# A change to a kernel

A Trainium2 kernel in raw Bass. Each change is traced through the code before it is run; then its result is given, and at the end why.

## The inputs

From the reference program:

~~~python
D_MODEL = 1024
BATCH = 1
SEQ = 256
DEPTH = 1
HEAD_DIM = 64
GRID_W = 64
NA_HEADS = 8
NA_WIN_ROWS = 8
NA_WIN_COLS = 16
NA_QCOL_BLOCK = 16
NA_KCOL_BLOCK = NA_QCOL_BLOCK + NA_WIN_COLS
DIL_CONFIGS = ((128, 1), (512, 4), (2048, 16))
DIL_HEADS_PER_GROUP = 4
DIL_N_GROUPS = len(DIL_CONFIGS)
DIL_QBLOCK = 64
ROT_DIM = HEAD_DIM // 4
ROPE_THETA = 500000.0
NA_WIDTH = NA_HEADS * HEAD_DIM
DIL_WIDTH = DIL_N_GROUPS * DIL_HEADS_PER_GROUP * HEAD_DIM
DIL_OUT_WIDTH = DIL_HEADS_PER_GROUP * HEAD_DIM
IN_WIDTH = 3 * NA_WIDTH + 3 * DIL_WIDTH + 2 * D_MODEL
PEER_HEADS = 8
PEER_NKEYS = 128
PEER_NEXPERTS = PEER_NKEYS * PEER_NKEYS
PEER_QDIM = 256
PEER_TOPK = 16
PEER_CHUNK = 256
PLE_DIM = 256
RMS_EPS = 1e-6
N_META = 16
EPS = 1e-6
SB_HEADS = 8
SB_HEAD_DIM = D_MODEL // 16
SB_WIDTH = SB_HEADS * SB_HEAD_DIM
SB_BLOCK = 128
GLA_HEADS = 4
GLA_DV = D_MODEL // 8
GLA_DK = GLA_DV // 2
GLA_WIDTH = GLA_HEADS * GLA_DV
GLA_KW = GLA_HEADS * GLA_DK
GLA_GATE_RANK = 16
def setup_inputs(seed=0):
    out = dict(first_inputs(seed))
    for name, value in second_inputs(seed + 1).items():
        if name != "x":
            out[name + "_2"] = value
    return out
def setup_inputs(seed=0):
    import zlib
    import numpy as np
    out = dict(_drawn_inputs(seed))
    spreads = {}
    factors = {'qk_norm_dil': 2.736,
     'norm_ple': 3.172,
     'b_gate_up_2': 2.716,
     'sb_norm_g_2': 9.507,
     'gla_norm_g_2': 16.177,
     'norm2_g_2': 9.083,
     'norm_f_g_2': 8.279}
    for name, (base, spread) in spreads.items():
        noise = np.random.default_rng([zlib.crc32(name.encode()), seed]).standard_normal(out[name].shape)
        drawn = base * np.exp(spread * noise) if base else spread * noise
        out[name] = jnp.asarray(drawn.astype(out[name].dtype))
    for name, factor in factors.items():
        out[name] = (out[name] * factor).astype(out[name].dtype)
    return out
~~~

## The kernel

This version passes the check below. Parts that the changes do not touch are left out, as marked.

~~~python
from contextlib import ExitStack
import numpy as np
import concourse.bass as bass
from concourse import mybir
F32 = mybir.dt.float32
U32 = mybir.dt.uint32
ALU = mybir.AluOpType
ACT = mybir.ActivationFunctionType
AX = mybir.AxisListType
P = 128
D = 1024
DC = D // P
TILES = 2
SEQ = TILES * P
EPS = 1e-6
NEG = -1e30
META = 16
HEAD = 64
NA_HEADS = 8
DIL_GROUPS, DIL_SLOTS = 3, 4
DIL_HEADS = DIL_GROUPS * DIL_SLOTS
GRID_W, GRID_ROWS = 64, SEQ // 64
# ... lines 23 to 29 left out
GLA_HEADS, GLA_DK, GLA_DV = 4, 64, 128
RANK = 16
# ... lines 32 to 34 left out
PEER_HEADS, KEYS, TOPK = 8, 128, 16
SLOTS = PEER_HEADS * TOPK
EXPERTS = KEYS * KEYS
RING = 8
# ... lines 39 to 42 left out
PAIR_HEADS = 2
PICKS = PEER_HEADS // PAIR_HEADS
PICK_ITERS = ITERS // PICKS
WSLOTS = 4
UNIT = 2048
BANKS = 5
OUT_BANK = BANKS
N_IN, N_BRANCH, N_OUT, N_Q1 = 23, 3, 4, 8
N_GATES = 8
ATT_UNITS = 4 + DIL_SLOTS
# ... lines 53 to 64 left out
N_CONST = _at
# ... lines 66 to 76 left out
        half = 1 << (level - 1)
# ... lines 78 to 106 left out
def build(nc, a, out):
    ctx = ExitStack()
    with ctx:
        def sb(name, shape, dt=F32):
            return ctx.enter_context(nc.sbuf_tensor(name, [P, *shape], dt))
        sems = {}
        def sem(name):
            if name not in sems:
                sems[name] = ctx.enter_context(nc.semaphore(name))
            return sems[name]
        ring = sb("ring", [RING, 2 * D])
# ... lines 118 to 121 left out
        X = sb("X", [TILES, D])
        hn = sb("hn", [TILES, D])
        hT = sb("hT", [DC, META + SEQ])
        const = sb("const", [N_CONST])
        gain = sb("gain", [1, D])
        head_gain = sb("head_gain", [2, 512])
        gain_col = sb("gain_col", [3, DC])
# ... lines 129 to 132 left out
        keys1 = sb("keys1", [2, KEYS])
        keys2 = sb("keys2", [PEER_HEADS, KEYS])
        pT = sb("pT", [2, SEQ])
        w_lr = sb("w_lr", [DC, RANK])
        w_gu = sb("w_gu", [GLA_HEADS * GLA_DK])
# ... lines 138 to 147 left out
        amax = sb("amax", [16])
# ... lines 149 to 168 left out
        sig = cut(flat, 7680, TILES, 2 * D)
        na_bias = cut(flat, 11776, NA_HEADS, 6 * GRID_W)
        dil_mask = cut(flat, 14848, TILES, DIL_GROUPS * SEQ)
        meta_x = cut(flat, 0, D)
# ... lines 173 to 175 left out
        qk_gain = cut(work, 6400, 4, HEAD)
# ... lines 177 to 180 left out
        qpT = cut(work, 0, 2 * PEER_HEADS, SEQ)
        tk = {n: cut(pick_tmp, PAIR_HEADS * TOPK * k, PAIR_HEADS, TOPK)
              for k, n in enumerate(("v1", "v2", "i1f", "i2f", "sc", "pos", "pa", "pb", "ia", "ib", "i1", "i2", "exp"))}
        at = len(tk) * PAIR_HEADS * TOPK
# ... lines 185 to 210 left out
        bank = [ctx.enter_context(nc.psum_tensor(f"bank{b}", [P, 512], F32)) for b in range(BANKS + 1)]
        job = {}
# ... lines 213 to 223 left out
        def filled(eng, name):
            b, turn = job[name]
            eng.wait_ge(sem(f"bank_filled{b}"), turn + 1)
            return bank[b]
        def drained(eng, name):
            b, turn = job[name]
            eng.wait_ge(sem(f"bank_drained{b}"), turn + 1)
        def drain_sem(name):
            return sem(f"bank_drained{job[name][0]}"), job[name][1] + 1
# ... lines 233 to 249 left out
        PHASE_TILE = [0, 1, 0, 1]
# ... lines 251 to 279 left out
        for phase in (2, 3):
# ... lines 281 to 292 left out
        def _(pe):
            units = [0]
            def unit():
                n = units[0]
                units[0] += 1
                pe.wait_ge(sem(f"weights_in{n % WSLOTS}"), 16 * (n // WSLOTS + 1))
                return wring[:, n % WSLOTS, :]
            def begun(ins):
                ins.then_inc(sem("unit_begun"), 1)
            def open_bank(name):
                b = place(name)
                n, turn = job[name]
                if turn:
                    pe.wait_ge(sem(f"bank_drained{n}"), turn)
                return b
            def fill(ins, name):
                ins.then_inc(sem(f"bank_filled{job[name][0]}"), 1)
# ... lines 310 to 318 left out
            def norm(name):
                _, _, rows, _, n = norm_place(name)
                pe.wait_ge(sem("rows_normed"), norm_no[name] + 1)
                turn_rows(name, rows, n)
            def to_rows(b, lo, w, cols, n_cols=256, rows=None, first=None):
                m = cols.stop - cols.start
                wv = w.rearrange("p (c n) -> p c n", c=DC)
                for c in range(DC):
                    ins = nc.tensor.matmul(b[0:m, lo:lo + n_cols], hT[:, c, cols], wv[:, c, :],
                                           start=(c == 0), stop=(c == DC - 1))
                    if c == 0 and first:
                        begun(ins)
                return ins
            def to_cols(b, w, cols, first=True, at=0):
                m = cols.stop - cols.start
                wv = w.rearrange("p (c n) -> p c n", c=DC)
                for ct in range(2):
                    for c in range(DC):
                        ins = nc.tensor.matmul(b[:, at + ct * m:at + (ct + 1) * m], wv[:, c, ct * P:(ct + 1) * P],
                                               hT[:, c, cols], start=(c == 0), stop=(c == DC - 1))
                        if first and ct == 0 and c == 0:
                            begun(ins)
# ... lines 341 to 347 stand in the diff
            for t in range(TILES):
                drained(pe, (f"mix{t}", 1))
            def project_in(u):
                w = unit()
                for t in range(TILES):
                    name = ("in", u // 2, t)
                    if u % 2 == 0:
                        open_bank(name)
# ... lines 356 to 367 stand in the diff
            for t in range(TILES):
                drained(pe, (("qkT", t), 4))
            def scores(n):
                t, u = divmod(n, ATT_UNITS)
                q_cols = slice(t * P, (t + 1) * P)
                for i in range(2 if u < 4 else 3):
                    if u < 4:
                        qh, kh = na_head(u, i), NA_HEADS + na_head(u, i)
                    else:
                        qh = 2 * NA_HEADS + i * DIL_SLOTS + u - 4
                        kh = qh + DIL_HEADS
                    if i % 2 == 0:
                        b = open_bank(("score", t, u, i // 2))
                    e = HEAD * (qh % 2)
                    ins = nc.tensor.matmul(b[:, (i % 2) * SEQ:(i % 2 + 1) * SEQ], qkT[e:e + HEAD, qh // 2, q_cols],
# ... lines 383 to 392 stand in the diff
                if n == ATT_UNITS:
                    pe.wait_ge(sem("attn_ready"), 1)
                pt = probT[:, n % 2, :]
                for i in range(2 if u < 4 else 1):
                    blocks = 2 if u < 4 else 6
                    for k in range(blocks):
                        if u < 4:
                            h = na_head(u, i)
                            o, col = acc[:, 0, h * HEAD:(h + 1) * HEAD], h * HEAD
                            p = pt[:, (2 * i + k) * P:(2 * i + k + 1) * P]
                        else:
                            o = acc[:, 1, (u - 4) * HEAD:(u - 3) * HEAD]
                            col = (NA_HEADS + (k // 2) * DIL_SLOTS + u - 4) * HEAD
                            p = pt[:, k * P:(k + 1) * P]
# ... lines 407 to 417 stand in the diff
                turn_rows(("attnT", t), attn[t], P, 6)
            for t in range(TILES):
                drained(pe, (("attnT", t), 1))
            for half in range(2):
                w = unit().rearrange("p (c n) -> p c n", c=4)
                for t in range(TILES):
                    b = open_bank(("na", half, t))
                    for c in range(4):
                        ins = nc.tensor.matmul(b[:, :], hT[:, c, tile_cols[t]], w[:, c, :], start=(c == 0), stop=(c == 3))
                        if c == 0 and t == 0:
                            begun(ins)
                    fill(ins, ("na", half, t))
            w = unit().rearrange("p (c n) -> p c n", c=2)
            for half in range(2):
                for t in range(TILES):
                    b = open_bank(("dil", half, t))
                    for c in range(2):
                        ins = nc.tensor.matmul(b[:, :], hT[:, 4 + c, tile_cols[t]], w[:, c, half * 512:(half + 1) * 512],
                                               start=(c == 0), stop=(c == 1))
                        if c == 0 and t == 0 and half == 0:
                            begun(ins)
                    fill(ins, ("dil", half, t))
            for t in range(TILES):
                pe.wait_ge(sem("merged"), t + 1)
# ... lines 442 to 467 stand in the diff
                    b = open_bank(("key", phase, g, half))
                    for i in range(PAIR_HEADS):
                        h = PAIR_HEADS * g + i
                        e = HEAD * half
                        if phase < 2:
                            q, k = qpT[:, 2 * h + half, t * P:(t + 1) * P], keys1[:, half, :]
                        else:
                            q, k = query2T[e:e + HEAD, h, :], keys2[e:e + HEAD, h, :]
                        ins = nc.tensor.matmul(b[:, i * P:(i + 1) * P], q, k, start=True, stop=True)
                    fill(ins, ("key", phase, g, half))
# ... lines 478 to 483 stand in the diff
            query1(0)
            def norm_cols(name):
                norm(name)
                drained(pe, (name, 1))
            def ple_gate_(t, half):
                name = ("ple_gate", t, half)
                b = open_bank(name)
                for u in range(2):
                    ins = to_rows(b, 256 * u, unit(), tile_cols[t], first=True)
                fill(ins, name)
            def ple_up(t):
                w = unit().rearrange("p (c n) -> p c n", c=2)
                for half in range(2):
                    b = open_bank(("ple", t, half))
                    for c in range(2):
                        ins = nc.tensor.matmul(b[:, :], pT[:, c, t * P:(t + 1) * P], w[:, c, half * 512:(half + 1) * 512],
# ... lines 500 to 502 left out
                    fill(ins, ("ple", t, half))
            def block2_cols(t):
                return slice(0, META + P) if t == 0 else tile_cols[t]
# ... lines 506 to 522 left out
            def gate_up(t):
                drained(pe, ("lr", t))
# ... lines 525 to 552 left out
            def stick_scores(t, hg):
                if hg == 0:
                    drained(pe, ("sbq", t))
                    drained(pe, ("sbk", t, 1))
# ... lines 557 to 578 left out
            def stick_out(t, hg):
                kbs = key_blocks(t)
                out_bank = open_bank(("stick_o", t)) if hg == 0 else bank[OUT_BANK]
                drained(pe, ("sbv", t))
                if t == 0:
                    drained(pe, ("sbv", "meta"))
                for k in range(len(kbs)):
                    drained(pe, ("stick_w", t, hg, k))
# ... lines 587 to 596 left out
            def gla_start(t):
                if t == 0:
                    drained(pe, ("gv", "meta"))
# ... lines 600 to 610 left out
                    drained(pe, "klast_meta")
# ... lines 612 to 616 left out
            def gla_decay(t, dt):
                if dt == 0:
                    pe.wait_ge(sem("log_decay"), t + 1)
                    drained(pe, ("gk", t))
# ... lines 621 to 626 left out
            def gla_heads(t, dt):
                out_bank = bank[OUT_BANK]
                if dt == 0:
                    open_bank(("gla_o", t))
                    drained(pe, ("gv", t))
                    drained(pe, "state0" if t else "state_meta")
# ... lines 633 to 659 left out
            def gla_end(t):
                if t == 0:
                    drained(pe, ("klast", t, 1))
# ... lines 663 to 667 left out
            def mixed_cols(t):
                pe.wait_ge(sem("mixed"), t + 1)
                turn_rows(("mixedT", t), hn[:, t, :], P)
                drained(pe, (("mixedT", t), 1))
# ... lines 672 to 691 left out
            for phase in range(PHASES):
                pe.wait_ge(sem("x_ready"), PHASE_OPEN[phase])
# ... lines 694 to 711 left out
        def _(pool):
# ... lines 713 to 721 left out
            for phase in range(PHASES):
                tile = PHASE_TILE[phase]
                table = a["experts1"] if phase < 2 else a["experts2"]
                for g in range(PICKS):
                    pool.wait_ge(sem("experts_picked"), phase * PICKS + g + 1)
                    first = g * PICK_ITERS
                    if phase == 0 and g == 0:
# ... lines 729 to 731 left out
                        first = 1
# ... lines 733 to 738 left out
        def _(sp):
            sp.dma_start(X[:, 0, :], a["x"][0:P, :]).then_inc(sem("x_in"), 16)
            sp.dma_start(X[:, 1, :], a["x"][P:SEQ, :]).then_inc(sem("x_in"), 16)
            def load(n, s, at):
                sp.dma_start(wring[:, s, :], a["weights"][at]).then_inc(sem(f"weights_in{s}"), 16)
# ... lines 744 to 762 left out
        def _(act):
            own = [0]
            def mark(ins):
                ins.then_inc(sem("act_step"), 1)
                own[0] += 1
                return own[0]
            def after(n):
                act.wait_ge(sem("act_step"), n)
            def step(ins):
                after(mark(ins))
# ... lines 773 to 779 stand in the diff
            act.dma_start(na_bias, a["na_bias"]).then_inc(sem("masks_in"), 16)
            act.dma_start(dil_mask, a["dil_mask"]).then_inc(sem("masks_in"), 16)
            small = [(gain[:, :, :], a["gain"][0:1].partition_broadcast(P)), (head_gain[:, :, :], a["head_gain"].partition_broadcast(P)),
                     (keys1[:, :, :], a["keys1"]), (keys2[:, :, :], a["keys2"]), (pT[:, :, :], a["pT"]),
                     (w_lr[:, :, :], a["w_lr"]), (w_gu[0:RANK + 1, :], a["w_gu"])]
            for dst, src in small:
                act.dma_start(dst, src).then_inc(sem("small_in"), 16)
            assert SMALL_IN == 16 * len(small)
            def inv_rms(v, width, last=None):
                step(nc.scalar.activation(v, v, ACT.Ln, scale=1.0 / width, bias=EPS))
                ins = nc.scalar.activation(v, v, ACT.Exp, scale=-0.5)
                if last:
                    ins.then_inc(sem(last), 1)
                else:
                    step(ins)
            def norm(name):
                _, x, rows, cols, n = norm_place(name)
                k = norm_no[name]
                if name in X_STATE:
                    act.wait_ge(sem("x_ready"), X_STATE[name])
                elif name == "meta":
                    act.wait_ge(sem("meta_in"), 16)
                else:
                    act.wait_ge(sem("x_in"), 32)
                v = stat[0:n, k:k + 1]
                step(nc.scalar.activation(rows, x, ACT.Square, accum_out=v))
                inv_rms(v, D, "inv_rms")
            def norm_cols(name):
                if name[:-1] in ("ffn", "n2"):
                    turned(name, norm_place(name)[3])
            def turned(name, cols, chunks=DC):
                for half in range(-(-chunks // 4)):
                    b = filled(act, (name, half))
                    n = min(4, chunks - 4 * half)
                    drain(nc.scalar.copy(hT[:, 4 * half:4 * half + n, cols],
                                         b[:, 0:n * P].rearrange("p (c t) -> p c t", c=n)), (name, half))
# ... lines 816 to 821 stand in the diff
                    if blk or t:
                        act.wait_ge(sem("squares_summed"), 2 * blk + t)
                    step(nc.scalar.activation(sq, b[:, :], ACT.Square))
                    drain(nc.scalar.copy(raw[:, t, blk * 512:(blk + 1) * 512], b[:, :]), ("in", blk, t))
            for t in range(TILES):
                act.wait_ge(sem("squares_summed"), 10)
                inv_rms(hstat[:, t, :], HEAD, "qk_inv_rms")
            for blk in range(5, 8):
                n = 512 if blk < 7 else 256
                for t in range(TILES):
                    b = filled(act, ("in", blk, t))
                    drain(nc.scalar.copy(val[:, t, (blk - 5) * 512:(blk - 5) * 512 + n], b[:, 0:n]), ("in", blk, t))
            for t in range(TILES):
                for j in range(5):
                    b = filled(act, (("qkT", t), j))
                    drain(nc.scalar.copy(qkT[:, 4 * j:4 * j + 4, t * P:(t + 1) * P],
                                         b[:, :].rearrange("p (c t) -> p c t", c=4)), (("qkT", t), j))
            for n in range(TILES * ATT_UNITS):
                t, u = divmod(n, ATT_UNITS)
                act.wait_ge(sem("score_max"), n + 1)
                p = prob[n % 2]
                if u < 4:
                    for i in range(2):
                        v = p[:, i * SEQ:(i + 1) * SEQ]
                        ins = nc.scalar.activation(v, v, ACT.Exp, bias=amax[:, 2 * (n % 2) + i:2 * (n % 2) + i + 1],
                                                   accum_out=asum[:, t, na_head(u, i):na_head(u, i) + 1])
                        if i == 0:
                            step(ins)
                else:
                    ins = nc.scalar.activation(p, p, ACT.Exp, bias=amax[:, 2 * (n % 2):2 * (n % 2) + 1],
                                               accum_out=asum[:, t, 4 + u:5 + u])
                ins.then_inc(sem("prob_ready"), 1)
                for half in range(1 if u < 4 else 2):
                    b = filled(act, (("probT", t, u), half))
                    if half == 0 and n >= 2:
# ... lines 857 to 881 stand in the diff
            query1(0)
            pick(0, 0)
            def ple_gate_(t, half):
                b = filled(act, ("ple_gate", t, half))
                drain(nc.scalar.activation(ple_gate[:, half * 512:(half + 1) * 512], b[:, :], ACT.Sigmoid), ("ple_gate", t, half))
            def log_sigmoid(name, rows, dst, signal):
                b = filled(act, name)
                step(nc.scalar.activation(dst, b[0:rows, 0:256], ACT.Abs))
                step(nc.scalar.activation(dst, dst, ACT.Exp, scale=-1.0))
                nc.scalar.activation(dst, dst, ACT.Ln, bias=1.0).then_inc(sem(signal), 1)
            def new_cols(t):
                return (0, META + P) if t == 0 else (META + P, P)
            def sbk_(t):
                at, n = new_cols(t)
                for i in range(2):
                    b = filled(act, ("sbk", t, i))
                    drain(nc.scalar.copy(sbk[:, 2 * i:2 * i + 2, at:at + n],
                                         b[:, 0:2 * n].rearrange("p (c t) -> p c t", c=2)), ("sbk", t, i))
            def sbq_(t):
                b = filled(act, ("sbq", t))
                drain(nc.scalar.mul(sbq, b[:, :].rearrange("p (c t) -> p c t", c=4), HEAD ** -0.5), ("sbq", t))
            def low_rank(t):
                _, n = new_cols(t)
                b = filled(act, ("lr", t))
                act.wait_ge(sem("ones_set"), t + 1)
                drain(nc.scalar.copy(lrT[0:RANK, META + P - n:META + P], b[0:RANK, 0:n]), ("lr", t))
            def gla_keys(t):
                _, n = new_cols(t)
                b = filled(act, ("gk", t))
                drain(nc.scalar.copy(gkT[:, :, META + P - n:META + P], b[:, 0:2 * n].rearrange("p (c t) -> p c t", c=2)), ("gk", t))
                b = filled(act, ("gq", t))
                drain(nc.scalar.mul(gqT, b[:, 0:2 * P].rearrange("p (c t) -> p c t", c=2), GLA_DK ** -0.5), ("gq", t))
# ... lines 914 to 917 left out
            def token_rows(name, t, dst, dst_meta):
                b = filled(act, (name, t))
                drain(nc.scalar.copy(dst, b[:, :]), (name, t))
                if t == 0:
                    b = filled(act, (name, "meta"))
                    drain(nc.scalar.copy(dst_meta, b[0:META, :]), (name, "meta"))
# ... lines 924 to 927 left out
            def gr(t):
                b = filled(act, ("gr", t))
                nc.scalar.activation(silu, b[:, :], ACT.Sigmoid).then_inc(sem("gr_sigmoid"), 1)
# ... lines 931 to 944 left out
            def stick_sums(t, hg):
                if hg:
                    act.wait_ge(sem("stick_half"), t + 1)
                for k in reversed(range(t + 2)):
                    n = META if k == 0 else P
                    b = filled(act, ("stick_w", t, hg, k))
                    drain(nc.scalar.activation(sb_a[0:n, k, :], b[0:n, :], ACT.Exp), ("stick_w", t, hg, k))
            def gla_start(t):
                if t == 0:
                    b = filled(act, "decay_meta")
                    drain(nc.scalar.activation(klm, b[:, 0:2 * META].rearrange("p (c t) -> p c t", c=2), ACT.Exp), "decay_meta")
                    b = filled(act, "klast_meta")
                    drain(nc.scalar.copy(klast[0:META, :, :], b[0:META, 0:2 * P].rearrange("p (c t) -> p c t", c=2)), "klast_meta")
            def gla_decay(t, dt):
                if dt:
                    act.wait_ge(sem("gla_qk"), 2 * t + 1)
                for i in range(3):
                    n = min(512, (LEVELS + 2) * P - 512 * i)
                    b = filled(act, ("decay", t, dt, i))
                    drain(nc.scalar.activation(expd[:, 512 * i:512 * i + n], b[:, 0:n], ACT.Exp), ("decay", t, dt, i))
            def gla_heads(t, dt):
                if t == 0:
# ... lines 967 to 969 left out
                    drain(nc.scalar.copy(klast[:, dt, :], b[:, 0:P]), ("klast", t, dt))
# ... lines 971 to 976 left out
            def query2(t, i):
                b = filled(act, ("query2", t, i))
                drain(nc.scalar.copy(query2T[:, 4 * i:4 * i + 4, :], b[:, :].rearrange("p (c t) -> p c t", c=4)), ("query2", t, i))
# ... lines 980 to 999 left out
        def _(dve):
            own = [0]
            def mark(ins):
                ins.then_inc(sem("dve_step"), 1)
                own[0] += 1
                return own[0]
            def after(n):
                dve.wait_ge(sem("dve_step"), n)
            def step(ins):
                after(mark(ins))
            def drain(ins, name):
                s, n = drain_sem(name)
                ins.then_inc(s, 1)
                dve.wait_ge(s, n)
            def norm(name):
                _, x, rows, cols, n = norm_place(name)
                k = norm_no[name]
                dve.wait_ge(sem("inv_rms"), k + 1)
                kind = name if name == "meta" else name[:-1]
                if kind in GAIN_ROW:
                    if kind == "ffn":
                        dve.wait_ge(sem("small_in"), SMALL_IN)
                    else:
                        dve.wait_ge(sem("next_gain_in"), 16 * GAIN_ROW[kind])
                    ins = nc.vector.scalar_tensor_tensor(out=rows, in0=x, scalar=stat[0:n, k:k + 1],
                                                         in1=gain[:, 0, :], op0=ALU.mult, op1=ALU.mult)
                    ins.then_inc(sem("rows_normed"), 1)
                    return
                nc.vector.tensor_scalar(rows, x, stat[0:n, k:k + 1], None, ALU.mult).then_inc(sem("rows_normed"), 1)
            def norm_cols(name):
                _, _, _, cols, n = norm_place(name)
                kind = name if name == "meta" else name[:-1]
                if kind in GAIN_ROW:
                    return
                g = gain_col[:, GAIN_COL[kind], :]
                if kind == "mix":
                    dve.wait_ge(sem("gains_in"), 32)
                for half in range(2):
                    b = filled(dve, (name, half))
# ... lines 1039 to 1048 stand in the diff
            for blk in range(5):
                for t in range(TILES):
                    drained(dve, ("in", blk, t))
                    nc.vector.tensor_reduce(hstat[:, t, 8 * blk:8 * blk + 8], sq.rearrange("p (h d) -> p h d", d=HEAD),
                                            AX.X, ALU.add).then_inc(sem("squares_summed"), 1)
            for t in range(TILES):
                dve.wait_ge(sem("qk_inv_rms"), t + 1)
                r = raw[:, t, :].rearrange("p (h d) -> p h d", d=HEAD)
                step(nc.vector.tensor_tensor(r, r, hstat[:, t, :].unsqueeze(2).to_broadcast([P, QK_HEADS, HEAD]), ALU.mult))
                at = 0
                for k, heads in enumerate((NA_HEADS, NA_HEADS, DIL_HEADS, DIL_HEADS)):
                    v = r[:, at:at + heads, :]
                    step(nc.vector.tensor_tensor(v, v, qk_gain[:, k, :].unsqueeze(1).to_broadcast([P, heads, HEAD]), ALU.mult))
                    at += heads
# ... lines 1063 to 1067 left out
                for dst, u, v in ((p[0], x1, cos), (p[1], x2, sin), (p[2], x2, cos), (p[3], x1, sin)):
# ... lines 1069 to 1071 left out
            for t in range(TILES):
                for u in range(8):
# ... lines 1074 to 1078 left out
                    if u < 4:
# ... lines 1080 to 1082 left out
                        drain(nc.vector.scalar_tensor_tensor(out=pv, in0=b[:, :].rearrange("p (h k) -> p h k", h=2), scalar=HEAD ** -0.5,
                                                             in1=na_bias[:, na_head(u, 0):na_head(u, 1) + 1:2, j * GRID_W:(j + 4) * GRID_W],
                                                             op0=ALU.mult, op1=ALU.add), ("score", t, u, 0))
                        nc.vector.tensor_reduce(m, pv, AX.X, ALU.max, negate=True).then_inc(sem("score_max"), 1)
                    else:
                        for half in range(2):
# ... lines 1089 to 1091 left out
                            drain(nc.vector.scalar_tensor_tensor(out=p[:, c], in0=b[:, 0:w], scalar=HEAD ** -0.5, in1=dil_mask[:, t, c],
                                                                 op0=ALU.mult, op1=ALU.add), ("score", t, u, half))
                        nc.vector.tensor_reduce(m[:, 0:1], p, AX.X, ALU.max, negate=True).then_inc(sem("score_max"), 1)
                dve.wait_ge(sem("weighed"), 8 * (t + 1))
                step(nc.vector.reciprocal(arec[:, 0:12], asum[:, t, 0:12]))
                step(nc.vector.tensor_tensor(attn[t][:, 0:512].rearrange("p (h d) -> p h d", d=HEAD),
# ... lines 1098 to 1103 left out
            for half in range(2):
                c = slice(512 * half, 512 * half + 512)
                for t in range(TILES):
                    b = filled(dve, ("na", half, t))
                    drain(nc.vector.tensor_tensor(hn[:, t, c], sig[:, t, c], b[:, :], ALU.mult), ("na", half, t))
            for half in range(2):
                c = slice(512 * half, 512 * half + 512)
                for t in range(TILES):
                    b = filled(dve, ("dil", half, t))
                    g = sig[:, t, D + 512 * half:D + 512 * half + 512]
                    drain(nc.vector.tensor_tensor(g, g, b[:, :], ALU.mult), ("dil", half, t))
# ... lines 1115 to 1129 stand in the diff
                for k, (src, gone, v, i) in enumerate(sources):
                    done[k] = mark(nc.vector.max(v[:, 0:8], src))
                for k, (src, gone, v, i) in enumerate(sources):
                    after(done[k])
                    mark(nc.vector.max_index(i[:, 0:8], v[:, 0:8], src))
                for k, (src, gone, v, i) in enumerate(sources):
                    ins = nc.vector.match_replace(gone, v[:, 0:8], src, -3.0e38)
                    if last_read and last_read[k]:
                        drain(ins, last_read[k])
                    else:
                        done[k] = mark(ins)
                for k, (src, gone, v, i) in enumerate(sources):
                    after(done[k])
                    done[k] = mark(nc.vector.max(v[:, 8:16], gone))
                for k, (src, gone, v, i) in enumerate(sources):
                    after(done[k])
                    n = mark(nc.vector.max_index(i[:, 8:16], v[:, 8:16], gone))
                after(n)
            def pick_keys(phase, g):
                sources = []
                for half, (v, ix) in enumerate((("v1", "i1"), ("v2", "i2"))):
                    b = filled(dve, ("key", phase, g, half))
                    for i in range(PAIR_HEADS):
                        sources.append((b[:, i * KEYS:(i + 1) * KEYS], keys_gone[:, 2 * half + i, :], tk[v][:, i, :], u32[ix][:, i, :]))
                top16(sources, [None, ("key", phase, g, 0), None, ("key", phase, g, 1)])
            def pick(phase, g):
# ... lines 1156 to 1192 left out
                nc.vector.tensor_tensor(pairs_of(gates[:, t, here]), tk["exp"],
                                        top_sum.unsqueeze(2).to_broadcast([P, PAIR_HEADS, TOPK]), ALU.mult).then_inc(sem("experts_picked"), 1)
# ... lines 1195 to 1197 left out
            def ple_up(t):
                for half in range(2):
                    c = slice(512 * half, 512 * half + 512)
                    drained(dve, ("ple_gate", t, half))
                    b = filled(dve, ("ple", t, half))
                    drain(nc.vector.tensor_tensor(ple_gate[:, c], ple_gate[:, c], b[:, :], ALU.mult), ("ple", t, half))
                nc.vector.tensor_tensor(X[:, t, :], X[:, t, :], ple_gate, ALU.add).then_inc(sem("x_ready"), 1)
            def log_sigmoid(name, rows, dst, signal):
                b, _ = job[name]
                z = bank[b]
                drain(nc.vector.scalar_tensor_tensor(out=dst, in0=z[0:rows, 0:256], scalar=0.0, in1=dst, op0=ALU.min, op1=ALU.subtract), name)
                nc.vector.tensor_scalar(dst, dst, 1.0 / GLA_TAU, None, ALU.mult).then_inc(sem(signal), 1)
            def low_rank(t):
                dve.wait_ge(sem("x_ready"), X_STATE[f"n1{t}"])
# ... lines 1212 to 1218 left out
            def gr(t):
                dve.wait_ge(sem("gr_sigmoid"), t + 1)
                b, _ = job[("gr", t)]
                drain(nc.vector.tensor_tensor(silu, silu, bank[b][:, :], ALU.mult), ("gr", t))
            def stick_log(t, hg):
                nkb = t + 2
                for k in reversed(range(nkb)):
# ... lines 1226 to 1232 left out
                    drain(nc.vector.scalar_tensor_tensor(out=lv, in0=b[0:n, :], scalar=0.0, in1=tmp, op0=ALU.max, op1=ALU.add), ("stick_z", t, hg, k))
# ... lines 1234 to 1243 left out
            def attention_sums(name, t, half):
                b = filled(dve, (name, t))
                drain(nc.vector.tensor_copy(hn[:, t, 512 * half:512 * half + 512], b[:, :]), (name, t))
            def gla_start(t):
                if t == 0:
                    drained(dve, "decay_meta")
                    nc.vector.tensor_tensor(klm, klm, gkT[:, :, 0:META], ALU.mult).then_inc(sem("key_meta"), 1)
                    b = filled(dve, "state_meta")
                    for h in range(GLA_HEADS):
# ... lines 1253 to 1256 left out
                        else:
                            drain(ins, "state_meta")
            def gla_qk(t, dt):
                for i in range(3):
                    drained(dve, ("decay", t, dt, i))
# ... lines 1262 to 1271 left out
            def gla_heads(t, dt):
                for h in (2 * dt, 2 * dt + 1):
                    if h:
                        dve.wait_ge(sem("gla_weights"), GLA_HEADS * t + h)
                    for half in range(2):
                        b = filled(dve, ("gla_a", t, h, half))
                        ls = slice(4 * half, 4 * half + 4)
                        drain(nc.vector.tensor_tensor(gla_a[:, ls, :], b[:, :].rearrange("p (l t) -> p l t", l=4), pairs[:, ls, :], ALU.mult),
# ... lines 1280 to 1282 left out
            def gla_end(t):
                attention_sums("gla_o", t, 1)
                if t == 0:
                    b = filled(dve, "state0")
                    for h in range(GLA_HEADS):
# ... lines 1288 to 1293 left out
                        else:
                            drain(ins, "state0")
# ... lines 1296 to 1312 left out
            def out2(t, half):
# ... lines 1314 to 1316 left out
                drain(nc.vector.tensor_tensor(X[:, t, c], X[:, t, c], b[:, :], ALU.add), name)
                if half:
                    nc.vector.tensor_copy(amax[:, 12:13], X[:, t, 0:1]).then_inc(sem("x_ready"), 1)
# ... lines 1320 to 1329 left out
            for phase in range(PHASES):
                t = PHASE_TILE[phase]
                for steps, lo, hi in segments(phase):
                    background(steps)
                    with dve.Fori(lo, hi) as i:
                        it = i + phase * ITERS
                        def finish(s):
                            dve.wait_ge(sem("gelu"), it * RING + s + 1)
                            gate = gates[:, t, bass.ds(i * RING + s, 1)]
# ... lines 1339 to 1341 left out
                            else:
                                n = DVE_SLOTS.index(s)
                                nc.vector.tensor_tensor(weight[:, n:n + 1], act_dot[:, s:s + 1], gate, ALU.mult).then_inc(sem("weight_ready"), 1)
# ... lines 1345 to 1358 left out
                nc.vector.tensor_tensor(rows, rows, acc[:, :, :], ALU.add).then_inc(sem("x_ready"), 1)
            norm("f1")
SMALL_IN = 16 * 7
# ... lines 1362 to 1366 left out
def layout(i):
    const, dil = constants()
# ... lines 1369 to 1380 left out
    half = np.arange(P) // GRID_W
# ... lines 1382 to 1386 left out
    keys2 = np.concatenate([i["sub_keys1_2"][0].transpose(2, 0, 1), i["sub_keys2_2"][0].transpose(2, 0, 1)], 0)
# ... lines 1388 to 1416 left out
~~~

## The check

Each version is built for the chip and then run in the instruction-level simulator with its race detector on. The run must end, and the outputs must be finite and agree with the reference within bounds. A version can fail by a data race, a semaphore race, a deadlock, NaN or inf, wrong values, a read of memory that it has not written, or a refusal by the build. The simulator fills memory that was never written with NaN and refuses most reads of bytes that still belong to an earlier tile. The race detector takes semaphore waits and drains, with what follows from them, as order. Queue order serves between TensorE's matmuls and transposes, except in the row-tile case below; on another engine it does not order a compute instruction's write after an earlier compute instruction's read, whatever the distance. It also counts as data races, when nothing orders them, two engines on one PSUM bank and 32-partition quadrant, reads included; two matmuls from different row tiles of one tiling mode into one bank and quadrant; and two Pool instructions in which different Q7 cores both read or both write the same 16 partitions, the cores being counted from each operand's start partition. A wait on an engine's compute instruction covers its earlier compute instructions. Most reads of SBUF or PSUM bytes last written under another tensor's name are refused, padding included.

## Change 1, to the kernel above

~~~diff
--- before.py
+++ after.py
@@ -341,7 +341,7 @@
                 return ins
             tile_cols = [slice(META + t * P, META + (t + 1) * P) for t in range(TILES)]
             both = slice(META, META + SEQ)
-            pe.wait_ge(sem("const_in"), 16)
+            pe.wait_ge(sem("ident_in"), 16)
             norm("mix0")
             norm("mix1")
             norm("meta")
@@ -356,12 +356,11 @@
                     ins = to_rows(bank[job[name][0]], 256 * (u % 2), w, tile_cols[t], first=(t == 0))
                     if u % 2 or u == N_IN - N_GATES - 1:
                         fill(ins, name)
-            def project_gate(g):
-                w = unit()
-                for t in range(TILES):
-                    fill(to_rows(open_bank(("gate", g, t)), 0, w, tile_cols[t], first=(t == 0)), ("gate", g, t))
+            def project_gate(g, t, w):
+                fill(to_rows(open_bank(("gate", g, t)), 0, w, tile_cols[t], first=(t == 0)), ("gate", g, t))
             for u in range(N_IN - N_GATES):
                 project_in(u)
+            pe.wait_ge(sem("const_in"), 16)
             for t in range(TILES):
                 pe.wait_ge(sem("qk_ready"), t + 1)
                 turn_rows(("qkT", t), raw[:, t, :], P, PAIRS)
@@ -383,10 +382,12 @@
                                            qkT[e:e + HEAD, kh // 2, :], start=True, stop=True)
                     if i == 1 or (u >= 4 and i == 2):
                         fill(ins, ("score", t, u, i // 2))
-            def weigh(n):
+            def turn_probs(n):
                 t, u = divmod(n, ATT_UNITS)
                 pe.wait_ge(sem("prob_ready"), n + 1)
                 turn_rows(("probT", t, u), prob[n % 2], P, 4 if u < 4 else 6)
+            def weigh(n):
+                t, u = divmod(n, ATT_UNITS)
                 drained(pe, (("probT", t, u), 0 if u < 4 else 1))
                 if n == 0:
                     drained(pe, ("in", 7, 1))
@@ -407,11 +408,14 @@
                         ins = nc.tensor.matmul(o, p, val[:, k % 2, col:col + HEAD], start=(k == 0), stop=(k == blocks - 1))
                 ins.then_inc(sem("weighed"), 1)
             scores(0)
+            scores(1)
             for n in range(TILES * ATT_UNITS):
-                if n + 1 < TILES * ATT_UNITS:
-                    scores(n + 1)
+                turn_probs(n)
                 if n % 2 == 0:
-                    project_gate(n // 2)
+                    gate_unit = unit()
+                project_gate(n // 2, n % 2, gate_unit)
+                if n + 2 < TILES * ATT_UNITS:
+                    scores(n + 2)
                 weigh(n)
             for t in range(TILES):
                 pe.wait_ge(sem("attn_ready"), t + 1)
@@ -442,26 +446,26 @@
                 turn_rows(("mergedT", t), hn[:, t, :], P)
             for t in range(TILES):
                 drained(pe, (("mergedT", t), 1))
-            def project_out(name, tiles):
-                for u in range(N_OUT):
-                    w = unit()
-                    for t in tiles:
-                        if u % 2 == 0:
-                            open_bank((name, u // 2, t))
-                        b = bank[job[(name, u // 2, t)][0]]
-                        ins = to_rows(b, 256 * (u % 2), w, tile_cols[t], first=(t == tiles[0]))
-                        if u % 2:
-                            fill(ins, (name, u // 2, t))
-            project_out("out1", range(TILES))
-            norm("ffn0")
-            norm("ffn1")
-            for t in range(TILES):
-                drained(pe, (f"ffn{t}", 1))
+            out_units = [unit() for _ in range(N_OUT)]
+            for t in range(TILES):
+                for half in range(2):
+                    b = open_bank(("out1", half, t))
+                    for u in range(2):
+                        ins = to_rows(b, 256 * u, out_units[2 * half + u], tile_cols[t], first=(t == TILES - 1))
+                    fill(ins, ("out1", half, t))
             def query1(g):
-                for h in (2 * g, 2 * g + 1):
-                    fill(to_cols(open_bank(("query1", h)), unit(), both), ("query1", h))
-                drained(pe, ("query1", 2 * g + 1))
-                key_scores(0, g)
+                w = [unit() for _ in range(PAIR_HEADS)]
+                for t in range(TILES):
+                    if g == 0:
+                        norm(f"ffn{t}")
+                        drained(pe, (f"ffn{t}", 1))
+                    b = open_bank(("query1", g, t))
+                    for i in range(PAIR_HEADS):
+                        ins = to_cols(b, w[i], tile_cols[t], first=(t == TILES - 1), at=2 * P * i)
+                    fill(ins, ("query1", g, t))
+                    if t == 0:
+                        drained(pe, ("query1", g, t))
+                        key_scores(0, g)
             def key_scores(phase, g):
                 t = PHASE_TILE[phase]
                 for half in range(2):
@@ -478,6 +482,8 @@
             def pick_keys(phase, g):
                 if phase >= 2 and g == 0:
                     drained(pe, ("query2", phase - 2, 1))
+                if phase == 1:
+                    drained(pe, ("query1", g, 1))
                 if phase:
                     key_scores(phase, g)
             pe.wait_ge(sem("small_in"), SMALL_IN)
@@ -773,7 +779,22 @@
             def drain(ins, name):
                 s, _ = drain_sem(name)
                 ins.then_inc(s, 1)
-            act.dma_start(const[:, :], a["const"]).then_inc(sem("const_in"), 16)
+            act.dma_start(const[:, 0:P], a["const"][:, 0:P]).then_inc(sem("ident_in"), 16)
+            act.dma_start(gain_col[:, :, :], a["gain_col"]).then_inc(sem("gains_in"), 16)
+            act.dma_start(qk_gain, a["qk_gain"].partition_broadcast(P)).then_inc(sem("gains_in"), 16)
+            act.dma_start(meta_x[0:META, :], a["meta"]).then_inc(sem("meta_in"), 16)
+            def mark(ins):
+                ins.then_inc(sem("act_step"), 1)
+                own[0] += 1
+                return own[0]
+            def after(n):
+                act.wait_ge(sem("act_step"), n)
+            def step(ins):
+                after(mark(ins))
+            def drain(ins, name):
+                s, _ = drain_sem(name)
+                ins.then_inc(s, 1)
+            act.dma_start(const[:, 0:P], a["const"][:, 0:P]).then_inc(sem("ident_in"), 16)
             act.dma_start(gain_col[:, :, :], a["gain_col"]).then_inc(sem("gains_in"), 16)
             act.dma_start(qk_gain, a["qk_gain"].partition_broadcast(P)).then_inc(sem("gains_in"), 16)
             act.dma_start(meta_x[0:META, :], a["meta"]).then_inc(sem("meta_in"), 16)
@@ -816,6 +837,7 @@
             tile_cols = [slice(META + t * P, META + (t + 1) * P) for t in range(TILES)]
             for name in ("mix0", "mix1", "meta"):
                 norm(name)
+            act.dma_start(const[:, P:], a["const"][:, P:]).then_inc(sem("const_in"), 16)
             for blk in range(5):
                 for t in range(TILES):
                     b = filled(act, ("in", blk, t))
@@ -857,25 +879,26 @@
                         act.wait_ge(sem("weighed"), n - 1)
                     w = 512 if half == 0 else 256
                     drain(nc.scalar.copy(probT[:, n % 2, 512 * half:512 * half + w], b[:, 0:w]), (("probT", t, u), half))
-                if n % 2 == 0:
-                    for g in range(TILES):
-                        b = filled(act, ("gate", n // 2, g))
-                        drain(nc.scalar.activation(sig[:, g, n * P:(n + 2) * P], b[:, 0:256], ACT.Sigmoid), ("gate", n // 2, g))
+                g, tile = divmod(n, TILES)
+                b = filled(act, ("gate", g, tile))
+                drain(nc.scalar.activation(sig[:, tile, 256 * g:256 * (g + 1)], b[:, 0:256], ACT.Sigmoid), ("gate", g, tile))
             for t in range(TILES):
                 turned(("attnT", t), tile_cols[t], 6)
             for t in range(TILES):
                 turned(("mergedT", t), tile_cols[t])
-            for name in ("ffn0", "ffn1"):
-                norm(name)
-                norm_cols(name)
+            norm("ffn0")
+            norm("ffn1")
             def next_gain(row, last):
                 act.wait_ge(sem("rows_normed"), norm_no[last] + 1)
                 act.dma_start(gain[:, :, :], a["gain"][row:row + 1].partition_broadcast(P)).then_inc(sem("next_gain_in"), 16)
             next_gain(1, "ffn1")
             def query1(g):
-                for h in (2 * g, 2 * g + 1):
-                    b = filled(act, ("query1", h))
-                    drain(nc.scalar.copy(qpT[:, 2 * h:2 * h + 2, :], b[:, :].rearrange("p (c t) -> p c t", c=2)), ("query1", h))
+                for t in range(TILES):
+                    if g == 0:
+                        norm_cols(f"ffn{t}")
+                    b = filled(act, ("query1", g, t))
+                    drain(nc.scalar.copy(qpT[:, 4 * g:4 * g + 4, t * P:(t + 1) * P],
+                                         b[:, :].rearrange("p (c t) -> p c t", c=4)), ("query1", g, t))
             def pick(phase, g):
                 act.wait_ge(sem("top_shifted"), PICKS * phase + g + 1)
                 nc.scalar.activation(tk["exp"], tk["exp"], ACT.Exp).then_inc(sem("top_exp"), 1)
@@ -1039,10 +1062,11 @@
                     drain(nc.vector.tensor_tensor(hT[:, 4 * half:4 * half + 4, cols],
                                                   b[:, 0:4 * n].rearrange("p (c t) -> p c t", c=4),
                                                   g[:, 4 * half:4 * half + 4].unsqueeze(2).to_broadcast([P, 4, n]), ALU.mult), (name, half))
-            dve.wait_ge(sem("const_in"), 16)
             for name in ("mix0", "mix1", "meta"):
                 norm(name)
                 norm_cols(name)
+            dve.wait_ge(sem("ident_in"), 16)
+            dve.wait_ge(sem("const_in"), 16)
             dve.wait_ge(sem("masks_in"), 32)
             bias = na_bias.rearrange("p h (j k) -> p (h j) k", k=GRID_W)
             step(nc.vector.tensor_tensor(bias, bias, cst("na_cols").unsqueeze(1).to_broadcast([P, NA_HEADS * 6, GRID_W]), ALU.add))
@@ -1115,15 +1139,13 @@
                     ins = nc.vector.tensor_tensor(hn[:, t, c], hn[:, t, c], g, ALU.add)
                     if half:
                         ins.then_inc(sem("merged"), 1)
-            for half in range(2):
-                for t in range(TILES):
+            for t in range(TILES):
+                for half in range(2):
                     c = slice(512 * half, 512 * half + 512)
                     b = filled(dve, ("out1", half, t))
                     drain(nc.vector.tensor_tensor(X[:, t, c], X[:, t, c], b[:, :], ALU.add), ("out1", half, t))
-                    if half:
-                        nc.vector.tensor_copy(amax[:, 12:13], X[:, t, 0:1]).then_inc(sem("x_ready"), 1)
-            norm("ffn0")
-            norm("ffn1")
+                nc.vector.tensor_copy(amax[:, 12:13], X[:, t, 0:1]).then_inc(sem("x_ready"), 1)
+                norm(f"ffn{t}")
             u32 = {n: v.bitcast(U32) for n, v in tk.items()}
             def top16(sources, last_read=None):
                 done = [own[0]] * len(sources)
~~~

### Trace

1. The hunks in order.
- PE opening: the wait `const_in` >= 16 becomes `ident_in` >= 16.
- PE gates: `project_gate(g, t, w)` does one tile per call, and the `const_in` wait moves below the input projections.
- PE attention: `weigh` splits into `turn_probs` and `weigh`; scores run two units ahead.
- PE `out1`/`query1`: four units are taken together and the loop is tile-major; `query1` banks are keyed `(g, t)`.
- PE `pick_keys`: phase 1 waits for the drain of `("query1", g, 1)`.
- ACT opening: the `const` load is cut to its first P columns on `ident_in`, and eight DMAs now stand where four stood, plus a second set of helper definitions.
- ACT: the rest of `const` is loaded after three norms.
- ACT: gates per tile, `ffn` norms, `query1` drain shape.
- DVE opening: the `const_in` wait moves below the mix norms.
- DVE `out1`: tile-major, with `norm` inside the loop.

2. ACT opening. In printed order the new queue is: `const[:, 0:P]` on `ident_in`, `gain_col` on `gains_in`, `qk_gain` on `gains_in`, `meta_x` on `meta_in`; then `mark`, `after`, `step`, `drain` defined again; then `const[:, 0:P]`, and, as context lines, `gain_col`, `qk_gain`, `meta_x` again. Redefining the helpers does no harm: `own` is not recreated, and the bodies are the same. The DMAs are not definitions, however. Both copies are issued.

3. Question: does anything separate the two copies of a load? Between the first `meta_x` load and the second ident load stand only `def` lines. No `act.wait_ge` is emitted, so the second ident DMA is issued while the first may be in flight. Both write `const[:, 0:P]`, 128 partitions by 512 bytes. The Trainium skill's page "DMA: Bandwidth & Descriptors" states that two DMAs through the same engine are not ordered: descriptors start in order, but an earlier one need not have finished writing, and only the completion semaphore orders them. So this is a write after a write on the same SBUF bytes with no order. The same holds for `gain_col`, `qk_gain` and `meta_x[0:META, :]`. That the bytes are equal does not supply an order.

4. Readers of those bytes. PE does `pe.wait_ge(sem("ident_in"), 16)` and then `norm("mix0")`, whose row transposes need an identity; `turn_rows` is left out, but the rename and the load's slice indicate columns 0:P. Final `ident_in` is 32. At 16 nothing shows that the second DMA has landed, so it may write while PE reads. On ACT, `act.wait_ge(sem("meta_in"), 16)` precedes the Square over the meta rows, and `meta_in` now ends at 32. On DVE, `dve.wait_ge(sem("gains_in"), 32)` precedes the read of `gain_col`, and `gains_in` ends at 64. All three waits sit at half of their totals.

5. The semaphores themselves. Each DMA's 16 is made up of separate engine completions, so 16 can be reached from parts of both ident loads, and 32 on `gains_in` from several mixtures. That is a wait that different increments can meet: a semaphore fault as well. Which is met first? The overlapping writes exist as soon as the second ident DMA runs, before any consumer's wait need be satisfied. PE's first use also waits for `rows_normed`, which needs the x loads, the ACT norm and the DVE scaling. So the conflict between the writes comes first.

6. Rest of `const`. `const[:, P:]` is loaded after ACT's norms; its reader on PE is gated by `const_in` after the projections, and DVE waits `const_in` 16 before `cst("na_cols")`. One DMA, one total of 16, disjoint columns from the ident load. DVE's mix norms read `stat` and `gain_col` only, so the moved wait costs nothing there.

7. Attention order. n=0: `scores(0)`, `scores(1)`, `turn_probs(0)`, gate (0,0), `scores(2)`, `weigh(0)`. n=1: `turn_probs(1)`, gate (0,1) with the unit taken at n=0, `scores(3)`, `weigh(1)`. n=15: `turn_probs(15)`, gate (7,1), no score, `weigh(15)`. ACT's `probT` copy at n>=2 waits `weighed` >= n-1, given by `weigh(n-2)`, issued before `turn_probs(n)`. No cycle there. DVE's guard on rewriting `prob[n % 2]` and the bank rotation in `place` are left out.

8. Gate columns: the old `n * P:(n + 2) * P` at n=2 is 256:512; the new one at g=1 is 256:512. `divmod(n, TILES)` gives tile n%2, matching PE. Equal.

9. `out1` units. `out_units = [unit() for _ in range(N_OUT)]` makes PE wait for four slots before any of their matmuls, and `begun` fires only at t=1. `WSLOTS` is 4. If the fourth load waits for the first of these units to have begun (the event that shows the preceding unit finished), PE and SP wait on each other for ever. `unit_begun` comes from a unit's first matmul, which by itself leaves that unit's later reads outstanding, so this is a serious suspicion. The loader's wait is in lines 744 to 762, left out, so it stays open; it would in any case be reached long after the start of the kernel.

10. `out1` drains: PE fills (half 0, t0), (1, t0), (0, t1), (1, t1); DVE drains in the same order and signals `x_ready` per tile. Tile 0's new `hT` columns are written by ACT after PE has moved on to tile 1's columns; `tile_cols` are disjoint. `X_STATE` is left out.

11. `query1`: `at=2 * P * i` with m=128 gives columns 0:512, one bank. ACT writes `qpT[:, 4g:4g+4, t*P:(t+1)*P]`, matching the index `2 * h + half`. Tile 0 is drained before `key_scores(0, g)`; tile 1 before phase 1. This closes. It holds two units at once, within four slots.

12. Weighing. Certain on every schedule: the duplicated loads at ACT's opening, with overlapping DMA writes and reads that a half-count wait does not protect. Next, from the same lines, the ambiguous `ident_in`, `meta_in` and `gains_in` waits. Possible later: the four-unit hold before `out1`. The forecast is a data race at the start of the kernel, on `const[:, 0:P]` or a neighbouring duplicated destination, with a semaphore race the nearest alternative.

Verdict before the run: it fails with a data race (chance of passing: 4 in 100).

### Result

The version failed with a data race.

~~~text
RaceCondition: Single-core race (core 0)
WRITE(const) without proper synchronization with prior op WRITE(const) that updates ident_in to 16, but this WRITE only waited on ident_in >= 0. Both are SDMA packets (numbered per (queue, engine) ring, over the whole run, in the order their producers registered them): prior is packets on HWDGE queue of Activation (qActDynamicHW) engines 0,1,2,3,4,5,6,7,8,9,10,11,12,13,14,15 (#0 on engine 0); current is packets on HWDGE queue of Activation (qActDynamicHW) engines 0,1,2,3,4,5,6,7,8,9,10,11,12,13,14,15 (#4 on engine 0): same ring (engine 0), but no packet from #0 up to (not including) #4 carries [cut]
Prior Instruction I-6563 : ACT DMACopy out=[dt.float32@const_set:[[3072, 128], [1, 128]]] in=[dt.float32@in_const_set:[[3072, 128], [1, 128]]] queue=qActDynamicHW mode=Copy oob_is_err=True cce_op=AluOpType.bypass single_packet=False ant_dge_precooked=True  update:S[ident_in]+=16
Current Instruction I-6567 : ACT DMACopy out=[dt.float32@const_set:[[3072, 128], [1, 128]]] in=[dt.float32@in_const_set:[[3072, 128], [1, 128]]] queue=qActDynamicHW mode=Copy oob_is_err=True cce_op=AluOpType.bypass single_packet=False ant_dge_precooked=True  update:S[ident_in]+=16
~~~

## Trying a fix

Steps 2 and 3 found it: I-6563 (#0) and I-6567 (#4) both write const[:, 0:P], unordered; the second waited for ident_in >= 0. The repeated four-load block must go. Step 9's four-unit hold likely deadlocks next, so units are taken lazily, the first announced at tile 0.

~~~diff
--- before.py
+++ after.py
@@ -447,10 +447,13 @@
             for t in range(TILES):
                 drained(pe, (("mergedT", t), 1))
-            out_units = [unit() for _ in range(N_OUT)]
+            out_units = []
             for t in range(TILES):
                 for half in range(2):
                     b = open_bank(("out1", half, t))
                     for u in range(2):
-                        ins = to_rows(b, 256 * u, out_units[2 * half + u], tile_cols[t], first=(t == TILES - 1))
+                        k = 2 * half + u
+                        if t == 0:
+                            out_units.append(unit())
+                        ins = to_rows(b, 256 * u, out_units[k], tile_cols[t], first=(t == (TILES - 1 if k else 0)))
                     fill(ins, ("out1", half, t))
             def query1(g):
@@ -784,19 +787,4 @@
             act.dma_start(qk_gain, a["qk_gain"].partition_broadcast(P)).then_inc(sem("gains_in"), 16)
             act.dma_start(meta_x[0:META, :], a["meta"]).then_inc(sem("meta_in"), 16)
-            def mark(ins):
-                ins.then_inc(sem("act_step"), 1)
-                own[0] += 1
-                return own[0]
-            def after(n):
-                act.wait_ge(sem("act_step"), n)
-            def step(ins):
-                after(mark(ins))
-            def drain(ins, name):
-                s, _ = drain_sem(name)
-                ins.then_inc(s, 1)
-            act.dma_start(const[:, 0:P], a["const"][:, 0:P]).then_inc(sem("ident_in"), 16)
-            act.dma_start(gain_col[:, :, :], a["gain_col"]).then_inc(sem("gains_in"), 16)
-            act.dma_start(qk_gain, a["qk_gain"].partition_broadcast(P)).then_inc(sem("gains_in"), 16)
-            act.dma_start(meta_x[0:META, :], a["meta"]).then_inc(sem("meta_in"), 16)
             act.dma_start(na_bias, a["na_bias"]).then_inc(sem("masks_in"), 16)
             act.dma_start(dil_mask, a["dil_mask"]).then_inc(sem("masks_in"), 16)
~~~

One load per destination leaves ident_in and meta_in at 16 and gains_in at 32, the counts waited for. In out1 the first unit's begun shows that the dil unit is finished, so the fourth load can likely proceed; the other three begin at tile 1, after the preceding unit's last read, and each still counts once. The left-out loader, X_STATE and bank rotation remain risks, but passing is more likely than not. Chance of passing: 70 in 100.

The patched version deadlocked.

~~~text
DeadlockException: Deadlock detected!
simulate(): machine quiescent with 46 timeline(s) still parked — deadlock:
  core 0 I-13006: parked on SemWait { wait: SyncWait { sync_type: semaphore, id: 126, ant_name: Some("slot_free"), wait_mode: sem_ge_reg, wait_value: None, wait_reg: Some("Pool_tmp_4052") }, receive_overhead_ns: 8 }
  core 0 I-13181: parked on SemWait { wait: SyncWait { sync_type: semaphore, id: 111, ant_name: Some("unit_begun"), wait_mode: sem_ge_reg, wait_value: None, wait_reg: Some("SP_tmp_6476") }, receive_overhead_ns: 0 }
  core 0 I-13271: parked on DeviceAcquire { device: Engine { engine: Activation, component: WAIT_STAGE }, role: OTHER, parts: DeviceParts { mask: 65535, mode: 0 } }
  core 0 I-1338: parked on DeviceAcquire { device: Engine { engine: PE, component: WAIT_STAGE }, role: OTHER, parts: DeviceParts { mask: 65535, mode: 0 } }
[cut]
~~~

### A second try, on top of the first

The first fault is gone: the write race no longer shows, and a deadlock it hid does. Pool waits on slot_free and SP on unit_begun; ACT and PE sit in WAIT_STAGE; the other timelines are cut. Pool stands past an experts_picked wait, so out1 and the first pick are likely behind. The change reorders query1's banks from query, query, key, key to query, key, key, query. With BANKS = 5, key(0,2,*) reopens banks of key(0,1,*). PE can wait there for DVE's top16 before filling ("query1", 2, 1), which ACT's query1 now needs, while DVE's loop waits for gelu, likely from ACT. Any g >= 1 can close this loop. The repair fills both tiles before opening key banks; g == 0 keeps its early keys.

~~~diff
--- before.py
+++ after.py
@@ -467,7 +467,10 @@
                         ins = to_cols(b, w[i], tile_cols[t], first=(t == TILES - 1), at=2 * P * i)
                     fill(ins, ("query1", g, t))
-                    if t == 0:
+                    if t == 0 and g == 0:
                         drained(pe, ("query1", g, t))
                         key_scores(0, g)
+                if g:
+                    drained(pe, ("query1", g, 0))
+                    key_scores(0, g)
             def key_scores(phase, g):
                 t = PHASE_TILE[phase]
~~~

For g >= 1 the bank order is again query, query, key, key, so ACT can copy both tiles before PE waits for a key bank. Each bank keeps its count of openings, and phase 0 reads only tile 0, whose drain is still awaited. Each group again opens four banks. The printed stall does not name PE's or ACT's wait, and the order of background steps is left out, so another cycle remains possible. Chance of passing: 62 in 100.

The patched version passed the check.

The run confirms that both edits together end the race and the deadlock (the patched version was not run on a chip). Deleting the repeated loads cures the race. Restoring query, query, key, key for `g >= 1` gives up filling tile 0's keys before tile 1's query there. The `out1` edit was never tested alone. Both deadlock explanations guess at left-out lines: the loader, `place` and the step order. "Any g >= 1 can close this loop" is not shown. Nor is "key(0,2,*) reopens banks of key(0,1,*)": if the five banks are taken in turn and nothing else opens one between, half 1 reopens the bank of `key(0,1,0)`, but half 0 reopens that of `("query1", 1, 0)`.

## Why change 1 failed

The deciding rule is in the Trainium skill's page "DMA: Bandwidth & Descriptors": sharing an engine or queue does not order a later DMA's write after an earlier DMA's write; a wait on the first one's completion semaphore does. Before the change each of these destinations had a single load, and each consumer waited for its semaphore's full total.

The second fault's rule: a fill that another engine waits for must not stand behind the opening of a bank whose drain depends, directly or through other engines, on that same fill. The deadlock and the passing reorder fit this; which wait closed the cycle is not printed.

On a chip the reported pair writes identical bytes, so that overlap alone need not spoil data. The doubled increments are worse: by the same page, `ident_in >= 16` can be met by early completions of both loads before either has fully landed. Whether a read would then be stale was not run.

The trace in hindsight. The forecast was right. Step 3 decided it. Step 6 is false where it says "DVE's mix norms read `stat` and `gain_col` only": `norm` also reads `x`, and `norm_cols` also reads the PSUM `bank`; neither is `const`, so its conclusion stands. Step 4 rested on the left-out `turn_rows`. Step 9's four-unit hold rested on the left-out loader and stays open: the race ended the first run, and the first try announces the first unit before the others are taken. Its sentence that `unit_begun` comes from a unit's first matmul is false for the `out1` units, whose signal the change puts on the first matmul of tile 1. Step 11's "This closes" checked columns and drains but not the key banks opened between the two query fills; the reorder of those lines turned the deadlock into a pass, so likely it did not close. The half-count waits of steps 4 and 5 follow from the code, but no run reports them; the patched version has none.

To carry over. When a change rewrites a run of `dma_start` lines, check that no load appears twice without a wait for the first one's completion between, counting the context lines below the insertion, and compare each semaphore's total increments with the values its waits use. When it reorders bank openings, check which engine's drain each opening waits for, and which fills now stand behind it.
